# A change to a kernel

A Trainium2 kernel in raw Bass. Each change is traced through the code before it is run; then its result is given, and at the end why.

## The inputs

From the reference program:

~~~python
D_MODEL = 1024
BATCH = 1
SEQ = 512
DEPTH = 1
SB_HEADS = 8
SB_HEAD_DIM = 64
SB_WIDTH = SB_HEADS * SB_HEAD_DIM
MLA_HEADS = 8
MLA_NOPE_DIM = 64
MLA_ROPE_DIM = 32
MLA_V_DIM = 64
MLA_Q_RANK = 384
MLA_KV_RANK = 256
MLA_WIDTH = MLA_HEADS * MLA_V_DIM
MLA_QK_DIM = MLA_NOPE_DIM + MLA_ROPE_DIM
Q_BLOCK = 128
ROPE_BASE = 10000.0
EPS = 1e-6
SPLITS = (SB_WIDTH, SB_WIDTH, SB_WIDTH, SB_WIDTH,
          MLA_Q_RANK, MLA_KV_RANK, MLA_ROPE_DIM, MLA_WIDTH,
          D_MODEL, D_MODEL)
IN_WIDTH = int(sum(SPLITS))
SPLIT_POINTS = tuple(int(v) for v in np.cumsum(SPLITS)[:-1])
PLE_DIM = 256
MIX_WIDTH = D_MODEL
GDN_WIDTH = D_MODEL // 2
GDN_HEAD_DIM = 128
GDN_HEADS = GDN_WIDTH // GDN_HEAD_DIM
FOX_WIDTH = MIX_WIDTH - GDN_WIDTH
FOX_HEAD_DIM = 64
FOX_HEADS = FOX_WIDTH // FOX_HEAD_DIM
CONV_WIDTH = 4
CHUNK = 64
D_FF = -(-8 * D_MODEL // (3 * 256)) * 256
IN_SIZES = [3 * GDN_WIDTH, GDN_WIDTH, GDN_HEADS, GDN_HEADS, 3 * FOX_WIDTH, FOX_HEADS]
def setup_inputs(seed=0):
    out = dict(first_inputs(seed))
    for name, value in second_inputs(seed + 1).items():
        if name != "x":
            out[name + "_2"] = value
    return out
def setup_inputs(seed=0):
    import zlib
    import numpy as np
    out = dict(_drawn_inputs(seed))
    spreads = {}
    factors = {'b_ada': 7.882,
     'norm_gain': 8.0,
     'q_norm_gain': 8.0,
     'w_uq': 5.191,
     'kv_norm_gain': 8.0,
     'ple_norm_w_2': 3.625}
    for name, (base, spread) in spreads.items():
        noise = np.random.default_rng([zlib.crc32(name.encode()), seed]).standard_normal(out[name].shape)
        drawn = base * np.exp(spread * noise) if base else spread * noise
        out[name] = __import__('jax').numpy.asarray(drawn.astype(out[name].dtype))
    for name, factor in factors.items():
        out[name] = (out[name] * factor).astype(out[name].dtype)
    return out
~~~

## The kernel

This version passes the check below. Parts that the changes do not touch are left out, as marked.

~~~python
import math
from contextlib import ExitStack
import concourse.bass as bass
import numpy as np
from concourse import mybir
F32 = mybir.dt.float32
F32R = mybir.dt.float32r
I32 = mybir.dt.int32
BF16 = mybir.dt.bfloat16
ALU = mybir.AluOpType
ACT = mybir.ActivationFunctionType
AX = mybir.AxisListType
S = 512
D = 1024
NB = D // 128
# ... lines 16 to 26 left out
V_NG, V_BA, V_AN, V_FN, V_PN, V_LN = 0, 8, 32, 40, 48, 56
V_QN, V_KN, V_GN, V_CV = 64, 67, 69, 70
V_DT, V_FB, V_AL, V_N1 = 118, 119, 120, 121
NVEC = 129
# ... lines 31 to 54 left out
class Sig:
    def __init__(self, sem, keys, step=1):
        self.sem = sem
        self.at = {k: (n + 1) * step for n, k in enumerate(keys)}
    def __call__(self, key=0):
        return self.sem, self.at[key]
class Steps:
    def __init__(self, sem):
        self.sem, self.n = sem, 0
    def tick(self):
        self.n += 1
        return self.sem, self.n
# ... lines 67 to 69 left out
    def wait_ge(self, sem, value):
        if self.met.get(id(sem), 0) < value:
            self.met[id(sem)] = value
            self.eng.wait_ge(sem, value)
# ... lines 74 to 92 left out
def delta_banks():
# ... lines 94 to 98 left out
    at = {k: (n + 1) % 8 for n, k in enumerate(order)}
    at.update({("w", h): (6, 7, 0, 1)[h] for h in range(4)})
    at.update({("u", t): (3, 5, 4, 3)[t] for t in range(4)})
    return at
# ... lines 103 to 135 left out
def build(nc, w_all, cst_d, rc_d, gc_d, rm_d, vec_d, x_d, xn_d, c_d, pos_d, ada_d, p_d, out_d):
    PLAN = chunks()
    OFF, at = [], 0
    for _, _, kb, n in PLAN:
        OFF.append(at)
        at += 128 * kb * n
    PIDX = {c[:2]: i for i, c in enumerate(PLAN)}
    WCH = [i for i, c in enumerate(PLAN) if c[0] != "ada"]
# ... lines 144 to 148 left out
    top = ExitStack()
    with top:
        def sem(n):
            return top.enter_context(nc.semaphore(n))
        def sig(n, keys=(0,), step=1):
            return Sig(sem(n), keys, step)
        def sb(stack, name, shape, dt=F32):
            return stack.enter_context(nc.sbuf_tensor(name, shape, dt))
        PB = [top.enter_context(nc.psum_tensor(f"pb{i}", [128, 512], F32)) for i in range(8)]
        cst = sb(top, "cst", [128, NCST])
        vec = sb(top, "vec", [128, NVEC])
        rcst = sb(top, "rcst", [128, 3, 128], F32R)
        bcst = sb(top, "bcst", [128, 4, 128], BF16)
        mod = sb(top, "mod", [128, 24])
# ... lines 163 to 169 stand in the diff
        wlo = sb(top, "wlo", [128, NHL, 1024], F32R)
        sq = sb(top, "sq", [128, 2, S])
        ssq = sb(top, "ssq", [128, S])
        rsb = sb(top, "rsb", [128, S])
        tmpf = sb(top, "tmpf", [128, 2, S])
# ... lines 175 to 177 left out
        cosk, sink = (sb(one, n, [128, S]) for n in ("cosk", "sink"))
        gbt = sb(one, "gbt", [128, NB, S])
        krs = gbt[0:96, 5, :]
        hhi = sb(one, "hhi", [128, NB, S], F32R)
        hlo = sb(one, "hlo", [128, NB, S], F32R)
# ... lines 183 to 188 stand in the diff
            plo = sb(pre, "plo", [128, 2, S], F32R)
            adab = sb(pre, "adab", [128, 8, D])
            posi = sb(pre, "posi", [128, S], I32)
            ang = sb(pre, "ang", [128, S])
            rn = sb(pre, "rn", [128, S])
# ... lines 194 to 212 left out
        with ExitStack() as s5:
            mhi = sb(s5, "mhi", [128, NB, S], F32R)
            mlo = sb(s5, "mlo", [128, NB, S], F32R)
# ... lines 216 to 219 left out
        with ExitStack() as hs:
            hhi2 = sb(hs, "hhi2", [128, NB, S], F32R)
            hlo2 = sb(hs, "hlo2", [128, NB, S], F32R)
# ... lines 223 to 225 left out
        with ExitStack() as hs:
            hhi3 = sb(hs, "hhi3", [128, NB, S], F32R)
# ... lines 228 to 253 left out
        with ExitStack() as hs:
            hlo3 = sb(hs, "hlo3", [128, NB, S], F32R)
        k2.close()
        with ExitStack() as ff:
            hhi4 = sb(ff, "hhi4", [128, NB, S], F32R)
            ahi = sb(ff, "ahi", [128, FFB, S], F32R)
            hlo4 = sb(ff, "hlo4", [128, NB, S], F32R)
# ... lines 261 to 264 left out
        identB, mcB, msB, mgB = (bcst[:, i, :] for i in range(4))
        nonesR, triR, identR = (rcst[:, i, :] for i in range(3))
        eps_c, one_c, dk_c, hpi_c, eps2_c = (epsc[:, i:i + 1] for i in range(5))
# ... lines 268 to 271 left out
        l2rt = [tmpf[:, 0, :], tmpf[:, 1, :]] + [fPT5[:, k, :] for k in range(5)] + [fP5[:, 4, :]]
        EG = [fP5[:, h, :] for h in range(4)]
        SD = [sq[:, 0, :], sq[:, 1, :], cbt2[:, 0, :], cbt2[:, 1, :]]
        KD = [tmpf[:, 0, :], tmpf[:, 1, :], fPT5[:, 0, :], fPT5[:, 1, :]]
        xn = xT[:, :, :].rearrange("p a b -> p (a b)").rearrange("p (a b) -> p a b", a=4)
        turn = ssq[:, :].rearrange("p (a b) -> p a b", a=4)
        KDEC, VBN = gq[:, 4:8, :], gq[:, 8:12, :]
        pp_, sg_ = tmpf, ssq
# ... lines 280 to 285 left out
        def vc(i, p0=0, p1=128):
            return vec[p0:p1, i:i + 1]
# ... lines 288 to 300 left out
        def ada_slot(n):
            r = n % 12
            return adab[:, r, :] if r < 8 else gbt[:, 2 * r - 16:2 * r - 14, :].rearrange("p a b -> p (a b)")
        def weights_of(name, idx):
            i = PIDX[name, idx]
            _, _, kb, n = PLAN[i]
# ... lines 307 to 325 left out
        XIN = [sig(f"d_x{t}", step=16) for t in range(4)]
        XBACK = [sig(f"d_xx{b}", step=16) for b in range(NB)]
        RAWIN = [sig(f"d_raw{r}", range(r, len(PLAN), NRAW), 16) for r in range(NRAW)]
        ADAIN = [sig(f"d_ada{r}", (r, r + 12), 16) for r in range(12)]
# ... lines 330 to 342 left out
        SQ = sig("act_sq", [("c", k) for k in range(5)] + [("o", k) for k in range(16)] +
                 [(r, m) for r in "wd" for m in range(8)] + TAIL[:8])
        SQD = sig("dve_sq")
        SS = sig("dve_ss", [("c", k) for k in (1, 2, 4)] + [("o", k) for k in range(2, 17)] +
                 [(r, m) for r in "wd" for m in range(1, 8)] + [("p", m) for m in range(1, 7)])
# ... lines 348 to 358 stand in the diff
        SBQK, SBMIN, SBLN, SBMAX, SBHI, SBLO0, SBLO1, SBSUF = (
            sig(n, range(8)) for n in ("pe_sbqk", "dve_sbmin", "act_sbln", "dve_sbmax", "act_sbhi", "pool_sblo",
                                       "dve_sblo", "pe_sbsuf"))
        SBW = sig("act_sbw", [(h, b) for h in range(8) for b in range(3)])
# ... lines 363 to 407 left out
        def sync_program(e):
            S_ = Queue(e)
            loaded = [0]
            def load(upto):
                while loaded[0] < min(upto, len(PLAN)):
                    i = loaded[0]
                    if i >= NRAW:
                        name, idx = PLAN[i - NRAW][:2]
                        if name == "ada":
                            S_.wait_ge(*ADA(idx))
                        else:
                            S_.wait_ge(*WLO(WN[i - NRAW]))
                    _, _, kb, n = PLAN[i]
                    e.dma_start(raw[:, i % NRAW, 0:kb * n], w_all[OFF[i]:OFF[i] + 128 * kb * n].rearrange(
                        "(p n) -> p n", p=128)).then_inc(RAWIN[i % NRAW].sem, 16)
                    loaded[0] += 1
            def load_ada(n):
                if n >= 12:
                    S_.wait_ge(*ADA(n - 12))
                e.dma_start(ada_slot(n), ada_rows(n)).then_inc(ADAIN[n % 12].sem, 16)
# ... lines 428 to 442 stand in the diff
                load_ada(n)
            load(9)
            for m in range(8):
                S_.wait_ge(*ZPLE(m))
                e.dma_start(ple[128 * m:128 * m + 128, :], zs[:, m, :]).then_inc(PLST.sem, 16)
            load(len(PLAN))
# ... lines 449 to 455 left out
        def pool_program(e):
            G = Queue(e)
            def rope_sum(key, dst, j):
                buf = (tmpf, sq)[j % 2]
                if j:
                    G.wait_ge(*ROPED(j - 2 if j > 1 else "kr"))
                G.wait_ge(*ROPEX(key))
                G.wait_ge(*ROPEY(key))
                e.tensor_tensor(dst, buf[64:96, 0, :], buf[64:96, 1, :], ALU.add).then_inc(ROPED.sem, 1)
            def sb_low(h):
                G.wait_ge(*QZERO(1))
                G.wait_ge(*SBHI(h))
                if h > 1:
                    G.wait_ge(*ROPED("kr"))
                if h:
# ... lines 471 to 477 stand in the diff
            for r in range(2):
                if r:
                    G.wait_ge(*QZERO(0))
                e.memset(qp[64 - 64 * r:128 - 64 * r, :, :].rearrange("p (m r) n -> p m r n", r=2)[:, :, r, :], 0.0
                         ).then_inc(QZERO.sem, 1)
            G.wait_ge(*POS())
            e.tensor_copy(ang[:, :], posi[:, :]).then_inc(GPS.sem, 1)
            G.wait_ge(*GPS.tick())
            G.wait_ge(*CST())
            e.tensor_scalar(ang[:, :], ang[:, :], cst[:, O_COL:O_COL + 1], None, ALU.mult).then_inc(GPS.sem, 1)
            parts, rest = [], 2 * math.pi
            for _ in range(4):
# ... lines 490 to 492 left out
            for step_ in (2048.0, 1.0):
                G.wait_ge(*GPS.tick())
                e.tensor_scalar(rn[:, :], ang[:, :], 1 / (2 * math.pi * step_), 12582912.0, ALU.mult, ALU.add
                                ).then_inc(GPS.sem, 1)
                G.wait_ge(*GPS.tick())
                e.tensor_scalar(rn[:, :], rn[:, :], 12582912.0, None, ALU.subtract).then_inc(GPS.sem, 1)
                for pt in parts:
                    G.wait_ge(*GPS.tick())
                    e.tensor_scalar(rk[:, :], rn[:, :], -step_ * pt, None, ALU.mult).then_inc(GPS.sem, 1)
                    G.wait_ge(*GPS.tick())
                    e.tensor_tensor(ang[:, :], ang[:, :], rk[:, :], ALU.add).then_inc(GPS.sem, 1)
            lim = float(np.float32(3.1415925))
            G.wait_ge(*GPS.tick())
# ... lines 506 to 510 left out
            G.wait_ge(*ZA(3))
            G.wait_ge(*SBPV(3))
            for h in range(8):
                rope_sum(h, qc[64:96, h, :], h + 1)
            for m in range(8):
                G.wait_ge(*MG(m))
                e.dma_start(xT[:, m, :], x_d[m * 128:m * 128 + 128, :]).then_inc(XBACK[m].sem, 16)
            G.wait_ge(*NRM("r1"))
            G.wait_ge(*RSQ(("n12", "exp")))
# ... lines 520 to 522 left out
            G.wait_ge(*L2N(7))
            G.wait_ge(*GZ(3))
            G.wait_ge(*GC())
            for h in range(3):
                G.wait_ge(*VD(("nt", h)))
                e.tensor_tensor(v3(Y[:, h, :]), v3(NM[:, h, :]), c3_(G_LT, gcst), ALU.mult).then_inc(GPS.sem, 1)
                G.wait_ge(*GPS.tick())
                e.tensor_tensor(v3(Y[:, h, :]), c3_(O_IDENT), v3(Y[:, h, :]), ALU.subtract).then_inc(YI.sem, 1)
            for c in (1, 2):
                G.wait_ge(*VD(("s", c - 1)))
                e.tensor_tensor(v3(sg_[:, :]), v3(st2[:, c % 2, :]), EE[:, :, c:c + 1].to_broadcast([128, 4, 128]),
                                ALU.mult).then_inc(RG.sem, 1)
            G.wait_ge(*proj("up", FFB - 1))
            G.wait_ge(*PLST(7))
            for m in range(4):
                e.dma_start(plr[:, m, :], ple[128 * m:128 * m + 128, :]).then_inc(PLIN[m].sem, 16)
        def tensor_program(e):
            T = Queue(e)
            free = [[] for _ in range(8)]
            def mm(out, lhs, rhs, start, stop):
                return e.matmul(out, lhs, rhs, start=start, stop=stop, skip_group_check=True)
# ... lines 544 to 546 left out
            def mm3(out, lh, ll, rh, rl, start, stop):
                mm(out, lh, rl, start, False)
                mm(out, ll, rh, False, False)
                return mm(out, lh, rh, False, stop)
# ... lines 551 to 564 left out
            def project_group(chs, act, order=range(8), split=True, between=None):
                ah, al, key = act
                order = list(order)
                def high(name, idx, m, b, k):
# ... lines 569 to 576 left out
                    mm(PB[b][0:m, :], lo[:, k, 0:m], ah[:, k, :], k == order[0], False)
                    mm(PB[b][0:m, :], hi[:, k, 0:m], ah[:, k, :], False, False)
                def low(name, idx, m, b, k):
                    hi, lo, w = weights_of(name, idx)
                    T.wait_ge(*LO(key(k)))
                    t = mm(PB[b][0:m, :], hi[:, k, 0:m], al[:, k, :], False, k == order[-1])
                    if k == order[-1]:
                        t.then_inc(PROJ.sem, 1)
                for k in order:
                    if between is not None:
                        between(k)
                    if k == order[-1]:
                        for ch in chs:
                            high(*ch, k)
                            low(*ch, k)
                    else:
                        for ch in chs:
                            high(*ch, k)
                        for ch in chs:
                            low(*ch, k)
# ... lines 597 to 622 left out
            h1 = (hhi, hlo, act1)
            def turn_x(b):
                T.wait_ge(*DIAG())
                bank(4 + b % 4)
                for t_ in range(4):
                    t = mm(PB[4 + b % 4][:, 128 * t_:128 * t_ + 128], xn[:, t_, 128 * b:128 * b + 128], turn[:, t_, :],
# ... lines 629 to 634 stand in the diff
            for b in range(4):
                turn_x(b)
            project_group([("sbq", i, 128, i) for i in range(4)], h1, between=lambda k: turn_x(k + 3) if 0 < k < 5 else None)
            for m in range(4):
                free[m] = [QPE(2 * m + 1)]
# ... lines 640 to 673 left out
            def sb_qk(h):
# ... lines 675 to 678 left out
                for kb in KB_ORDER:
                    out = sb_out(h, kb)
                    bank(3 * (h % 2) + BK[kb])
                    mm(out, kp[:, h // 2, 128 * kb:128 * kb + 128], qp[:, h, 128 * kb:512], kb != 3, False)
                    t = mm(out[:, 0:128], identB, msB, False, False)
                t.then_inc(SBQK.sem, 1)
            def sb_suffix(h):
                i = h % 2
                T.wait_ge(*SBMAX(h))
                for kb in range(4):
                    mm(sb_out(h, kb)[:, 128 * (3 - kb):128 * (4 - kb)], cb(O_TRI if kb == 3 else O_NONES),
# ... lines 690 to 692 left out
                for kb in range(3):
                    for jb in range(kb, 3):
                        o = 128 * (jb - kb)
                        for src in (sph, spl):
                            t = mm(sb_out(h, kb)[:, o:o + LEN[jb]], triR if jb == kb else nonesR,
# ... lines 698 to 701 left out
            def sb_pv(pr):
# ... lines 703 to 705 left out
                for kb in range(4):
                    for i in range(2):
                        t = mm(PB[6][64 * i:64 * i + 64, 128 * kb:512],
# ... lines 709 to 1127 left out
            def last_sum(i):
# ... lines 1129 to 1132 left out
                e.matmul(PB[5 - i][:, c], ones, sq[:, 0, c], start=False, stop=True).then_inc(NRM.sem, 1)
# ... lines 1134 to 1145 left out
        def scalar_program(e):
# ... lines 1147 to 1150 left out
            def conv(name, idx=0, look=LOOK):
                while split_to[0] < min(PIDX[name, idx] + 1 + look, len(PLAN)):
                    i = split_to[0]
                    split_to[0] += 1
                    if PLAN[i][0] == "ada":
                        continue
                    w, n = WN[i], PLAN[i][2] * PLAN[i][3]
                    A.wait_ge(*RAW(i))
                    if w >= NHL:
                        A.wait_ge(*used(w - NHL))
                    copy(whi[:, w % NHL, 0:n], raw[:, i % NRAW, 0:n]).then_inc(WHI.sem, 1)
            def root(dst, b, n, key, bias=eps_c, scale=0.0):
                A.wait_ge(*NRM(key))
                e.activation(dst, PB[b][:, :], ACT.Ln, bias=bias, scale=1.0 / n).then_inc(RSQ.sem, 1)
                A.wait_ge(*RSQ((key, "ln")))
                e.activation(dst, dst, ACT.Exp, scale=-0.5, bias=scale).then_inc(RSQ.sem, 1)
            e.dma_start(pf[:, :, :], p_d.rearrange("(a p) n -> p a n", p=128)).then_inc(PIN.sem, 16)
            e.dma_start(vec[:, :], vec_d).then_inc(VEC.sem, 16)
            e.dma_start(cst[:, :], cst_d).then_inc(CST.sem, 16)
# ... lines 1170 to 1207 stand in the diff
                    conv("sbq", 3, 0)
            conv("sbq", 3)
            for m in range(4):
                A.wait_ge(*proj("sbq", m))
                for r in range(2):
                    copy(qp[64 * r:64 * r + 64, 2 * m + r, :], PB[m][64 * r:64 * r + 64, :], scale=0.125
# ... lines 1214 to 1222 left out
            A.wait_ge(*ACS.tick())
            e.activation(cosk[:, :], rn[:, :], ACT.Sin, scale=-1.0, bias=hpi_c).then_inc(TRIG.sem, 1)
# ... lines 1225 to 1230 left out
            def filler_a():
                for m in range(5):
                    conv(*(("cq", m) if m < 3 else ("ckv", m - 3)))
                    if m == 3:
                        yield
                        root(rsb[:, :], 6, 384, "cq")
# ... lines 1237 to 1239 left out
                    e.activation((ssq[:, :], sq[:, 1, :], sq[:, 0, :], ssq[:, :], sq[:, 0, :])[m], gbt[:, m, :], ACT.Square
# ... lines 1241 to 1246 left out
                root(rsb[:, :], 6, 256, "kv")
# ... lines 1248 to 1259 left out
            def sb_pre(h):
# ... lines 1261 to 1263 left out
                A.wait_ge(*ACS.tick())
                e.activation(x, x, ACT.Ln, bias=one_c).then_inc(SBLN.sem, 1)
# ... lines 1266 to 1315 left out
            for p_ in range(4):
                A.wait_ge(*proj("uk", 0, p_))
                copy(kc[0:64, 2 * p_, :], PB[p_][0:64, :], scale=qs).then_inc(KCA.sem, 1)
# ... lines 1319 to 1343 left out
            def filler_b():
                for m in range(8):
                    conv("gb", m)
                    if m == 2:
                        e.preload_act_table_set(SILU)
                        for k in range(8):
                            A.wait_ge(*(GAE(k) if k < 6 else GA67(k)))
                            e.activation(gax[:, k, :], gax[:, k, :], ACT.Tanh, scale=0.5).then_inc(TGA.sem, 1)
# ... lines 1352 to 1355 left out
                    if m == 7:
                        for k in range(4):
                            A.wait_ge(*ZA(k))
                            A.wait_ge(*GBK(k))
                            copy(hhi[:, k, :], zs[:, k, :]).then_inc(HI.sem, 1)
# ... lines 1361 to 1364 left out
            def comb_high(ks):
                A.wait_ge(*proj("gb", 7))
                for k in ks:
                    A.wait_ge(*COMB(k))
                    copy(hhi[:, 4 + k, :], zs[:, 4 + k, :]).then_inc(HI.sem, 1)
# ... lines 1370 to 1390 left out
            for m in range(9):
                if m < 8:
                    A.wait_ge(*GBE(m))
                    e.activation(gbt[:, m, :], gbt[:, m, :], ACT.Tanh, scale=0.5).then_inc(TGB.sem, 1)
# ... lines 1395 to 1403 left out
            for m in range(8):
# ... lines 1405 to 1408 left out
                copy(hhi2[:, m, :], xT[:, m, :], scale=sc8[:, 8 + m:9 + m]).then_inc(HI.sem, 1)
                if m > 1:
                    A.wait_ge(*SS(("o", 2 * m - 2)))
                e.activation(sq[:, 1, :] if m else ssq[:, :], xT[:, m, :], ACT.Square).then_inc(SQ.sem, 1)
# ... lines 1413 to 1419 left out
            e.activation(pr_[:, 1:2], vc(V_AL, 0, 96), ACT.Exp).then_inc(ALX.sem, 1)
            A.wait_ge(*LG1())
            e.activation(lg[:, :], lg[:, :], ACT.Exp).then_inc(ACS.sem, 1)
            A.wait_ge(*ACS.tick())
            e.activation(lg[:, :], lg[:, :], ACT.Ln, bias=one_c[0:96, :]).then_inc(LG2.sem, 1)
# ... lines 1425 to 1436 left out
            copy(nhi[:, :, :], nat[:, :, 0:4], scale=-1.0).then_inc(HI.sem, 1)
            A.wait_ge(*proj("fv", 3))
            for t_ in (0, 1, 3):
                copy(fv[:, t_, :], PB[t_][:, :], scale=nat[:, t_, 100:101]).then_inc(FV.sem, 1)
            def make_cb(h):
                A.wait_ge(*CBM(h))
                A.wait_ge(*SMMAX(("f", h - 2)))
                copy(cbt2[:, h % 2, :], PB[7][:, :], scale=-1.0).then_inc(CB.sem, 1)
# ... lines 1445 to 1495 left out
            for pr in PAIRS:
                A.wait_ge(*PD(("y", 6, pr)))
                copy(beside(Y, pr), blocks8(4 * pr + 1, 0), scale=-1.0).then_inc(AD.sem, 1)
# ... lines 1499 to 1505 left out
            for t_ in range(4):
# ... lines 1507 to 1511 left out
                A.wait_ge(*ACS.tick())
                e.activation(rso[:, t_, :], rso[:, t_, :], ACT.Ln, bias=eps_c, scale=1.0 / 128).then_inc(ACS.sem, 1)
                A.wait_ge(*ACS.tick())
                e.activation(rso[:, t_, :], rso[:, t_, :], ACT.Exp, scale=-0.5).then_inc(AD.sem, 1)
            def square(r, m):
# ... lines 1517 to 1519 left out
                e.activation((sq[:, 1 - m % 2, :]) if m else ssq[:, :], xT[:, m, :], ACT.Square).then_inc(SQ.sem, 1)
            def high(r, m, gain):
                A.wait_ge(*TXR((r, m)))
                copy(hhi4[:, m, :], xT[:, m, :], scale=vc(gain + m)).then_inc(HI.sem, 1)
# ... lines 1524 to 1533 left out
            root(rsb[:, :], 7, D, "ffn")
            e.preload_act_table_set(SILU)
            for j in range(FFB):
                conv("gt", j)
                A.wait_ge(*SCALED(("g", j)))
                e.activation(tmpf[:, j % 2, :], tmpf[:, j % 2, :], ACT.Silu).then_inc(SG.sem, 1)
                conv("up", j)
                A.wait_ge(*GU(j))
                copy(ahi[:, j, :], tmpf[:, j % 2, :]).then_inc(HI.sem, 1)
# ... lines 1543 to 1550 left out
            root(rsb[:, :], 7, D, "ple")
# ... lines 1552 to 1554 left out
            def gate(k):
                m, c = k[1], half(k)
                A.wait_ge(*SCALED(k))
                e.activation(tmpf[:, m % 2, c], tmpf[:, m % 2, c], ACT.Tanh, scale=0.5).then_inc(PGT.sem, 1)
            def gated(k):
# ... lines 1560 to 1563 left out
                e.activation(sq[:, 1 - m % 2, c] if m else ssq[:, :], xT[:, m, c], ACT.Square).then_inc(SQ.sem, 1)
                copy(xT[:, m, c], xT[:, m, c], scale=vc(V_LN + m)).then_inc(XSC.sem, 1)
            def last_root(i):
                c = slice(256 * i, 256 * i + 256)
                A.wait_ge(*NRM(f"fin{i}"))
                e.activation(sq[:, 1, c], PB[5 - i][:, c], ACT.Ln, bias=eps_c, scale=1.0 / D).then_inc(RSQ.sem, 1)
                A.wait_ge(*RSQ((f"fin{i}", "ln")))
                e.activation(sq[:, 1, c], sq[:, 1, c], ACT.Exp, scale=-0.5).then_inc(RSQ.sem, 1)
# ... lines 1572 to 1583 left out
            copy(xT[:, 7, 256:512], xT[:, 7, 256:512], scale=vc(V_LN + 7)).then_inc(XSC.sem, 1)
# ... lines 1585 to 1587 left out
        def vector_program(e):
            V = Queue(e)
            split_to = [0]
            def tt(out, a, b, op):
                return e.tensor_tensor(out, a, b, op)
            def stt(out, a, s, b, op0, op1):
                return e.scalar_tensor_tensor(out, a, s, b, op0, op1)
            def ada(n, w):
                V.wait_ge(*CIN())
# ... lines 1597 to 1604 stand in the diff
                    split_to[0] += 1
                    if PLAN[i][0] == "ada":
                        V.wait_ge(*RAW(i))
                        ada(PLAN[i][1], raw[:, i % NRAW, :])
                        continue
                    w, n = WN[i], PLAN[i][2] * PLAN[i][3]
                    V.wait_ge(*WHI(w))
                    tt(wlo[:, w % NHL, 0:n], raw[:, i % NRAW, 0:n], fr(whi[:, w % NHL, 0:n]), ALU.subtract
                       ).then_inc(WLO.sem, 1)
            def low(key, out, src, hi):
                V.wait_ge(*HI(key))
                tt(out, src, fr(hi), ALU.subtract).then_inc(LO.sem, 1)
# ... lines 1617 to 1622 stand in the diff
            e.memset(epsc[:, 4:5], EPS * EPS)
            e.memset(epsc[:, 3:4], math.pi / 2).then_inc(EPSR.sem, 1)
            for k in range(2):
# ... lines 1626 to 1657 stand in the diff
                conv("sbk", m)
                V.wait_ge(*proj("sbk", m))
                e.tensor_copy(kp[:, m, :], PB[4 + m][:, :]).then_inc(KPE.sem, 1)
            e.tensor_copy(bcst[:, 0, :], cb(O_IDENT))
            V.wait_ge(*RCF())
            for i in range(3):
                e.tensor_copy(bcst[:, i + 1, :], rcf[:, 128 * i:128 * i + 128])
# ... lines 1665 to 1673 left out
            def rope(key, j, b, tp):
                buf = (tmpf, sq)[j % 2]
# ... lines 1676 to 1680 left out
                e.stream_shuffle(r0, x, SWAP).then_inc(DVS.sem, 1)
                tt(r1, x, cosk[64:96, :], ALU.mult).then_inc(ROPEX.sem, 1)
                V.wait_ge(*DVS.tick())
                tt(r0, r0, sink[64:96, :], ALU.mult).then_inc(ROPEY.sem, 1)
            def latent_normed(key, lo_, n_, g_):
                V.wait_ge(*RSQ((key, "exp")))
                for m in range(n_):
                    k = lo_ + m
                    V.wait_ge(*SQ(("c", k)))
                    stt(gbt[:, k, :], gbt[:, k, :], vc(g_ + m), rsb[:, :], ALU.mult, ALU.mult).then_inc(CQN.sem, 1)
            def filler_a():
                for m in range(5):
# ... lines 1693 to 1699 left out
                    if m in (1, 2, 4):
                        if m == 2:
                            V.wait_ge(*SS(("c", 1)))
                        sum_in("c", m, sq[:, m % 2, :], ssq[:, :])
# ... lines 1704 to 1785 left out
            def softmax_norm(f, h):
                P, rs, i = weights_in(f, h), mrs if f == "m" else frs, h % 2
                V.wait_ge(*SMEXP((f, h)))
                e.reciprocal(rs[:, i, :], rs[:, i, :]).then_inc(DVS.sem, 1)
                V.wait_ge(*DVS.tick())
# ... lines 1791 to 1805 left out
            def fox_max(h):
# ... lines 1807 to 1811 left out
                for qi in QI_ORDER:
                    t = e.tensor_tensor_reduce(
                        out=fP[:, i, PO[qi]:PO[qi] + QN[qi]], in0=PB[3 * i + QB[qi]][:, QO[qi]:QO[qi] + QN[qi]],
                        in1=cbt2[:, i, 0:QN[qi]], scale=1.0, scalar=-3.0e38, op0=ALU.add, op1=ALU.max,
                        accum_out=fnm[:, i, qi:qi + 1])
# ... lines 1817 to 1828 left out
            def filler_b():
                for m in range(8):
# ... lines 1831 to 1833 left out
                    if m == 7:
                        for k in range(4):
                            low(("o", k), hlo[:, k, :], zs[:, k, :], hhi[:, k, :])
                    yield
                for m in range(8):
                    V.wait_ge(*proj("wa", m // 2, m % 2))
                    V.wait_ge(*TGA(m))
                    stt(gax[:, m, :], gax[:, m, :], 1.0, PB[WA_BANK[m]][:, :], ALU.add, ALU.mult).then_inc(WAE.sem, 1)
# ... lines 1842 to 1847 left out
            def comb(pr):
# ... lines 1849 to 1851 left out
                for k in ((), (), (0, 1, 2), (3,))[pr]:
                    low(("o", 4 + k), hlo[:, 4 + k, :], zs[:, 4 + k, :], hhi[:, 4 + k, :])
# ... lines 1854 to 1872 left out
                    comb(pr)
                    next(fb)
                else:
                    next(fb)
                    comb(pr)
# ... lines 1878 to 1885 stand in the diff
                    V.wait_ge(*proj("wb", m // 2, m % 2))
                    V.wait_ge(*TGB(m))
                    stt(gbt[:, m, :], gbt[:, m, :], 1.0, PB[m % 4][:, :], ALU.add, ALU.mult).then_inc(WBE.sem, 1)
                    V.wait_ge(*WBE(m))
                    tt(gbt[:, m, :], gbt[:, m, :], gax[:, m, :], ALU.add).then_inc(MG.sem, 1)
                if m:
                    low(("m", m - 1), mlo[:, m - 1, :], gbt[:, m - 1, :], mhi[:, m - 1, :])
                if m < 8:
                    conv("wb", m // 2)
            tt(sc8[:, 8:16], vec[:, V_N1:V_N1 + 8], vec[:, V_AN:V_AN + 8], ALU.mult).then_inc(G12.sem, 1)
# ... lines 1896 to 1898 left out
            for m in range(8):
# ... lines 1900 to 1903 left out
                stt(xT[:, m, :], PB[4 + m if m < 2 else (m - 2) % 4][:, :], mod[:, 16 + m:17 + m], xT[:, m, :], ALU.mult,
                    ALU.add).then_inc(TXR.sem, 1)
                V.wait_ge(*HI(("2", m)))
                stt(hlo2[:, m, :], xT[:, m, :], sc8[:, 8 + m:9 + m], fr(hhi2[:, m, :]), ALU.mult, ALU.subtract
                    ).then_inc(LO.sem, 1)
                if m:
                    if m > 1:
                        V.wait_ge(*SS(("o", 2 * m - 1)))
                    sum_in("o", 2 * m, sq[:, 1, :], ssq[:, :])
                    sum_in("o", 2 * m + 1, sq[:, 0, :], ssq2[:, :])
            V.wait_ge(*SS(("o", 15)))
            stt(ssq2[:, :], ssq[:, :], EPS, ssq2[:, :], ALU.mult, ALU.add).then_inc(SS.sem, 1)
            rs2 = ssq[:, :]
            conv("small")
            tt(pr_[:, 0:1], vc(V_DT, 0, 96), vc(V_FB, 0, 96), ALU.add).then_inc(DVS.sem, 1)
            V.wait_ge(*ALX())
            e.tensor_scalar(pr_[:, 1:2], pr_[:, 1:2], -1.0, None, ALU.mult)
            V.wait_ge(*DVS.tick())
            V.wait_ge(*proj("small"))
            V.wait_ge(*RSQ(("n12", "exp")))
            tt(rowt[0:96, :], PB[3][0:96, :], rs2[0:96, :], ALU.mult).then_inc(DVS.sem, 1)
            V.wait_ge(*DVS.tick())
            e.tensor_scalar(rowt[0:96, :], rowt[0:96, :], pr_[:, 0:1], s1c, ALU.add, ALU.mult).then_inc(ROW1.sem, 1)
            V.wait_ge(*ROW1())
            e.tensor_scalar(lg[:, :], rowt[0:96, :], 40.0, None, ALU.min).then_inc(LG1.sem, 1)
            for m in range(8):
# ... lines 1930 to 1932 left out
                if m < 4:
                    stt(fqo[:, m, :], PB[m if m < 3 else 7][:, :], 0.125, rs2, ALU.mult, ALU.mult).then_inc(FQK.sem, 1)
                else:
                    tt(fk[:, m - 4, :], PB[m][:, :], rs2, ALU.mult).then_inc(FQK.sem, 1)
                if m == 4:
                    V.wait_ge(*LG2())
                    tt(lg[:, :], lg[:, :], rowt[0:96, :], ALU.max).then_inc(DVS.sem, 1)
                    V.wait_ge(*DVS.tick())
                    e.tensor_scalar(lg[:, :], lg[:, :], pr_[:, 1:2], None, ALU.mult).then_inc(DVS.sem, 1)
                    V.wait_ge(*DVS.tick())
                    V.wait_ge(*RM())
                    e.tensor_tensor_scan(rowt[0:96, :], rmk[:, :], lg[:, :], 0.0, ALU.mult, ALU.add).then_inc(DVS.sem, 1)
                    V.wait_ge(*DVS.tick())
                    e.tensor_copy(rowt[96:128, :], rs2[96:128, :]).then_inc(DVS.sem, 1)
                    V.wait_ge(*DVS.tick())
# ... lines 1948 to 1951 left out
                    low(("r", 0), rlo[:, :], rowt[:, :], rhi[:, :])
                if m > 3:
                    V.wait_ge(*RSQ(("r1", "exp")))
                    for k in (2 * m - 8, 2 * m - 7):
                        stt(xT[:, k, :], xT[:, k, :], vc(V_N1 + k), rsb[:, :], ALU.mult, ALU.mult).then_inc(TX1B.sem, 1)
# ... lines 1957 to 1962 left out
            tt(cols[:, 1, :, :], nat[:, :, 0:4], nat[:, :, 32:36], ALU.add).then_inc(COL1.sem, 1)
            V.wait_ge(*HI(("n", 0)))
            stt(nlo[:, :, :], nat[:, :, 0:4], -1.0, fr(nhi[:, :, :]), ALU.mult, ALU.subtract).then_inc(LO.sem, 1)
# ... lines 1966 to 1970 left out
            def filler_q():
                for m in range(12):
# ... lines 1973 to 1980 left out
                    e.tensor_scalar(y, x[:, 3:S + 3], vc(V_CV + 4 * m + 3), None, ALU.mult).then_inc(DVS.sem, 1)
                    for j in range(3):
                        V.wait_ge(*DVS.tick())
                        t = stt(y, x[:, j:S + j], vc(V_CV + 4 * m + j), y, ALU.mult, ALU.add)
                        if j < 2:
                            t.then_inc(DVS.sem, 1)
# ... lines 1987 to 2031 left out
            for h in (0, 2):
# ... lines 2033 to 2040 left out
                if h:
                    V.wait_ge(*GC())
                    V.wait_ge(*VD(("nt", 3)))
                    tt(v3(Y[:, 3, :]), v3(NM[:, 3, :]), c3_(G_LT, gcst), ALU.mult).then_inc(DVS.sem, 1)
                    V.wait_ge(*DVS.tick())
# ... lines 2046 to 2071 left out
            def gated(t_):
# ... lines 2073 to 2075 left out
                stt(gzs[:, :, c], v3(PB[6 + t_ % 2][:, :]), vc(V_GN), gzs[:, :, c], ALU.mult, ALU.mult).then_inc(VD.sem, 1)
# ... lines 2077 to 2084 left out
            for c in range(1, 4):
# ... lines 2086 to 2095 left out
                if c < 3:
# ... lines 2097 to 2099 left out
                    tt(st2[:, (c + 1) % 2, :], sg_[:, :], PB[2 + c % 2][:, :], ALU.add).then_inc(VD.sem, 1)
# ... lines 2101 to 2107 left out
            def residual(r, m, b):
                tt(xT[:, m, :], xT[:, m, :], PB[b][:, :], ALU.add).then_inc(TXR.sem, 1)
            def gained(r, m, gain):
                V.wait_ge(*HI((r, m)))
                stt(hlo4[:, m, :], xT[:, m, :], vc(gain + m), fr(hhi4[:, m, :]), ALU.mult, ALU.subtract).then_inc(LO.sem, 1)
# ... lines 2113 to 2128 left out
            for j in range(FFB):
# ... lines 2130 to 2135 left out
                tt(s_, PB[2 * (j % 4)][:, :], rsb[:, :], ALU.mult).then_inc(SCALED.sem, 1)
# ... lines 2137 to 2140 left out
                tt(u_, PB[2 * (j % 4) + 1][:, :], rsb[:, :], ALU.mult).then_inc(SCALED.sem, 1)
# ... lines 2142 to 2153 left out
            def gate_in(k):
# ... lines 2155 to 2158 left out
                tt(tmpf[:, m % 2, c], PB[b][:, c], rsb[:, c], ALU.mult).then_inc(SCALED.sem, 1)
            def gate_out(k):
# ... lines 2161 to 2163 left out
                stt(s_, s_, 1.0, plr[:, m % 4, c], ALU.add, ALU.mult).then_inc(PGM.sem, 1)
                V.wait_ge(*PGM(k))
                tt(xT[:, m, c], xT[:, m, c], s_, ALU.add).then_inc(TXR.sem, 1)
# ... lines 2167 to 2188 left out
            tt(sq[:, 0, 256:512], xT[:, 7, 256:512], xT[:, 7, 256:512], ALU.mult).then_inc(SQD.sem, 1)
# ... lines 2190 to 2229 left out
def weights(a):
    w_in, w_in2 = a["w_in"][0], a["w_in_2"][0]
    at = np.cumsum([0, 512, 512, 512, 512, 384, 256, 32, 512, 1024, 1024])
# ... lines 2233 to 2244 left out
    ada = np.ascontiguousarray(a["w_ada"][0].T)
# ... lines 2246 to 2326 left out
~~~

## The check

Each version is built for the chip and then run in the instruction-level simulator with its race detector on. The run must end, and the outputs must be finite and agree with the reference within bounds. A version can fail by a data race, a semaphore race, a deadlock, NaN or inf, wrong values, a read of memory that it has not written, or a refusal by the build. The simulator fills memory that was never written with NaN and refuses most reads of bytes that still belong to an earlier tile.

## Change 1, to the kernel above

~~~diff
--- before.py
+++ after.py
@@ -163,7 +163,8 @@
         sc8 = sb(top, "sc8", [128, 16])
         epsc = sb(top, "epsc", [128, 5])
         rsx = sb(top, "rsx", [128, 4])
-        sb(top, "pad", [128, 28])
+        mod0 = sb(top, "mod0", [128, 24])
+        sb(top, "pad", [128, 4])
         xT = sb(top, "xT", [128, NB, S])
         raw = sb(top, "raw", [128, NRAW, 1024])
         whi = sb(top, "whi", [128, NHL, 1024], F32R)
@@ -183,6 +184,7 @@
         gst = ExitStack()
         cbt = sb(gst, "cbt", [128, D])
         junk = sb(gst, "junk", [128, D], BF16)
+        junk2 = rsb[:, :].bitcast(BF16)
         with ExitStack() as pre:
             pf = sb(pre, "pf", [128, 2, S])
             phi = sb(pre, "phi", [128, 2, S], F32R)
@@ -348,11 +350,10 @@
         ACS, DVS, GPS = Steps(sem("act_step")), Steps(sem("dve_step")), Steps(sem("pool_step"))
         CONST, EPSR, ANG, ROPE = (sig(n) for n in ("dve_const", "dve_eps", "pool_ang", "dve_rope"))
         TRIG = sig("act_trig", ("sin", "cos"))
-        XSQ, DIAG, XTR = sig("act_xsq", range(4)), sig("dve_diag"), sig("pe_xtr", range(NB))
+        XSQ, XSD, DIAG, XTR = sig("act_xsq", (0, 2)), sig("dve_xsq", (1, 3)), sig("dve_diag"), sig("pe_xtr", range(NB))
         RSQ = sig("act_rsqrt", [(k, s_) for k in ("x", "cq", "kv", "r1", "n12", *range(8), "ffn", "ple", "fin0", "fin1")
                                 for s_ in ("ln", "exp")])
         ADA = sig("dve_ada", range(24))
-        MODS = sig("dve_mods", range(NB))
         ZPLE = sig("act_zple", range(8))
         QZERO = sig("pool_qzero", (0, 1))
         QPE, KPE, SBV = sig("act_qp", range(8)), sig("dve_kp", range(4)), sig("act_sbv", range(4))
@@ -428,15 +429,12 @@
             load(1)
             for n in range(2):
                 load_ada(n)
-            load(2)
+            load(3)
             for t_ in range(4):
                 e.dma_start(xn[:, t_, :], xn_d[128 * t_:128 * t_ + 128, :]).then_inc(XIN[t_].sem, 16)
-            for n in range(2, 8):
-                load_ada(n)
-                if n in (2, 3, 4):
-                    load(n + 1)
-            load(6)
-            for n in range(8, 14):
+            for n in range(2, 14):
+                if n < 5:
+                    load(n + 2)
                 load_ada(n)
             load(7)
             for n in range(14, 16):
@@ -471,7 +469,7 @@
                     G.wait_ge(*SBSUF(h - 1))
                 e.tensor_tensor(spl[:, 0:896], sp[:, h % 2, 0:896], fr(sph[:, 0:896]), ALU.subtract).then_inc(SBLO0.sem, 1)
             e.dma_start(cbt[:, :], c_d.to_broadcast([128, D])).then_inc(CIN.sem, 16)
-            G.wait_ge(*MODS(7))
+            G.wait_ge(*ADA(15))
             e.dma_start(rcf[:, :], rc_d).then_inc(RCF.sem, 16)
             e.dma_start(posi[:, :], pos_d.to_broadcast([128, S])).then_inc(POS.sem, 16)
             G.wait_ge(*proj("pp", 1, 3))
@@ -629,6 +627,9 @@
                            True, True)
                 t.then_inc(XTR.sem, 1)
                 free[4 + b % 4] = [HI(("1", b))]
+            T.wait_ge(*EPSR())
+            for _ in range(20):
+                mm(PB[7][:, :], bcst[:, 0, :], bcst[:, :, :].rearrange("p a b -> p (a b)"), True, True)
             for m in range(8):
                 project("pp", m // 4, 128, m % 4, (phi, plo, lambda k: ("p", k)), n0=128 * (m % 4))
                 free[m % 4] = [ZPLE(m)]
@@ -1170,38 +1171,35 @@
             e.preload_act_table_set(EXPLN)
             def x_square(t_):
                 A.wait_ge(*XIN[t_]())
-                if t_ > 1:
-                    A.wait_ge(*XSQ(t_ - 2))
-                e.activation((sq, tmpf)[t_ % 2][:, :, :].rearrange("p a b -> p (a b)"), xn[:, t_, :], ACT.Square,
+                e.activation((sq, tmpf)[t_ // 2][:, :, :].rearrange("p a b -> p (a b)"), xn[:, t_, :], ACT.Square,
                              accum_out=rsx[:, t_:t_ + 1]).then_inc(XSQ.sem, 1)
             def modulated(b):
                 A.wait_ge(*XTR(b))
-                A.wait_ge(*MODS(b))
+                A.wait_ge(*ADA(2 * b + 1))
                 if b > 1:
                     A.wait_ge(*LO(("1", b - 2)))
                 for out in (tmpf[:, b % 2, :], hhi[:, b, :]):
-                    t = e.activation(out, PB[4 + b % 4][:, :], ACT.Identity, scale=sc8[:, b:b + 1], bias=mod[:, b:b + 1])
+                    t = e.activation(out, PB[4 + b % 4][:, :], ACT.Identity, scale=mod[:, 8 + b:9 + b], bias=mod[:, b:b + 1])
                 t.then_inc(HI.sem, 1)
             A.wait_ge(*PIN())
             for k in range(2):
                 copy(phi[:, k, :], pf[:, k, :]).then_inc(HI.sem, 1)
-            conv("pp", 1, 0)
             for m in range(8):
                 A.wait_ge(*proj("pp", m // 4, m % 4))
                 copy(zs[:, m, :], PB[m % 4][:, :], scale=0.5).then_inc(ZPLE.sem, 1)
-                if 0 < m < 5:
-                    x_square(m - 1)
-                if m == 3:
+                if m == 1:
+                    conv("pp", 1, 0)
                     conv("sbq", 0, 0)
-                if m == 6:
-                    conv("sbq", 1, 0)
-                if m == 4:
-                    A.wait_ge(*XSQ(3))
+                if m in (2, 4):
+                    x_square(m - 2 if m == 2 else 2)
+                if m == 5:
+                    A.wait_ge(*XSQ(2))
+                    A.wait_ge(*XSD(3))
                     A.wait_ge(*EPSR())
                     e.activation(rsx[:, :], rsx[:, :], ACT.Ln, bias=eps_c, scale=1.0 / D).then_inc(RSQ.sem, 1)
                     A.wait_ge(*RSQ(("x", "ln")))
                     e.activation(rsx[:, :], rsx[:, :], ACT.Exp, scale=-0.5).then_inc(RSQ.sem, 1)
-            conv("sbq", 2, 0)
+                    conv("sbq", 1, 0)
             for b in range(NB):
                 modulated(b)
                 if b == 0:
@@ -1597,8 +1595,13 @@
                 if n:
                     V.wait_ge(*ADA(n - 1))
                 at = n if n >= 16 else n // 2 + 8 * (n % 2)
-                e.tensor_tensor_reduce(out=junk[:, :], in0=w, in1=cbt[:, :], scale=1.0, scalar=0.0, op0=ALU.mult,
-                                       op1=ALU.add, accum_out=mod[:, at:at + 1]).then_inc(ADA.sem, 1)
+                e.tensor_tensor_reduce(out=junk[:, :], in0=w, in1=cbt[:, :], scale=vc(V_NG + at - 8) if 8 <= at < 16 else 1.0,
+                                       scalar=mod0[:, at:at + 1],
+                                       op0=ALU.mult, op1=ALU.add, accum_out=mod[:, at:at + 1]).then_inc(ADA.sem, 1)
+            def x_square(t_):
+                V.wait_ge(*XIN[t_]())
+                e.tensor_tensor_reduce(out=junk2[:, :], in0=xn[:, t_, :], in1=xn[:, t_, :], scale=1.0, scalar=0.0,
+                                       op0=ALU.mult, op1=ALU.add, accum_out=rsx[:, t_:t_ + 1]).then_inc(XSD.sem, 1)
             def conv(name, idx=0, look=LOOK):
                 while split_to[0] < min(PIDX[name, idx] + 1 + look, len(PLAN)):
                     i = split_to[0]
@@ -1617,6 +1620,7 @@
             def sum_in(r, k, src, dst):
                 V.wait_ge(*SQ((r, k)))
                 tt(dst, dst, src, ALU.add).then_inc(SS.sem, 1)
+            e.memset(bcst[:, :, :], 0.0)
             e.memset(epsc[:, 0:1], EPS)
             e.memset(epsc[:, 1:2], 1.0)
             e.memset(epsc[:, 2:3], math.log(128 ** -0.5))
@@ -1626,32 +1630,34 @@
                 low(("p", k), plo[:, k, :], pf[:, k, :], phi[:, k, :])
             conv("pp", 0, 0)
             V.wait_ge(*VEC())
-            e.tensor_scalar(sc8[:, 0:8], vec[:, V_BA + 8:V_BA + 16], 1.0, None, ALU.add).then_inc(DVS.sem, 1)
+            e.tensor_copy(mod0[:, 0:24], vec[:, V_BA:V_BA + 24]).then_inc(DVS.sem, 1)
             V.wait_ge(*DVS.tick())
-            for b in range(NB):
-                if b == 1:
+            stt(mod0[:, 8:16], mod0[:, 8:16], one_c, vec[:, V_NG:V_NG + 8], ALU.add, ALU.mult).then_inc(DVS.sem, 1)
+            V.wait_ge(*DVS.tick())
+            for n in range(16):
+                V.wait_ge(*ADAIN[n % 12](n))
+                ada(n, ada_slot(n))
+                if n == 1:
                     conv("pp", 1, 0)
-                if b == 2:
+                    conv("sbq", 0, 0)
+                    x_square(1)
+                    V.wait_ge(*XSD(1))
+                    x_square(3)
                     V.wait_ge(*CST())
                     V.wait_ge(*RSQ(("x", "exp")))
                     for t_ in range(4):
                         t = e.tensor_scalar(turn[:, t_, :], ident, rsx[:, t_:t_ + 1], None, ALU.mult)
                     t.then_inc(DIAG.sem, 1)
                     conv("sbq", 1, 0)
-                for n in (2 * b, 2 * b + 1):
-                    V.wait_ge(*ADAIN[n % 12](n))
-                    ada(n, ada_slot(n))
-                    if n == 4:
-                        conv("sbq", 2, 0)
-                if b == 2:
+                if n == 2:
                     low(("1", 0), hlo[:, 0, :], tmpf[:, 0, :], hhi[:, 0, :])
+                if n == 3:
+                    conv("sbq", 2, 0)
+                    low(("1", 1), hlo[:, 1, :], tmpf[:, 1, :], hhi[:, 1, :])
                     conv("sbq", 3, 0)
-                V.wait_ge(*ADA(2 * b + 1))
-                tt(mod[:, b:b + 1], mod[:, b:b + 1], vc(V_BA + b), ALU.add)
-                stt(sc8[:, b:b + 1], mod[:, 8 + b:9 + b], sc8[:, b:b + 1], vc(V_NG + b), ALU.add, ALU.mult
-                    ).then_inc(MODS.sem, 1)
-                if b > 1:
-                    low(("1", b - 1), hlo[:, b - 1, :], tmpf[:, (b - 1) % 2, :], hhi[:, b - 1, :])
+                if n > 4 and n % 2 == 0:
+                    k = n // 2 - 1
+                    low(("1", k), hlo[:, k, :], tmpf[:, k % 2, :], hhi[:, k, :])
             low(("1", 7), hlo[:, 7, :], tmpf[:, 1, :], hhi[:, 7, :])
             conv("sbq", 3)
             for m in range(4):
@@ -1878,8 +1884,6 @@
             for _ in fb:
                 pass
             V.wait_ge(*ADA(23))
-            tt(mod[:, 16:24], mod[:, 16:24], vec[:, V_BA + 16:V_BA + 24], ALU.add).then_inc(DVS.sem, 1)
-            V.wait_ge(*DVS.tick())
             e.tensor_scalar(mod[:, 16:24], mod[:, 16:24], 0.5, None, ALU.mult).then_inc(GATE.sem, 1)
             for m in range(9):
                 if m < 8:
~~~

### Trace

1. Hunks in order.
- `mod0` [128,24] is carved from `pad` (28 becomes 4).
- `junk2` is a BF16 view of `rsb`.
- `XSQ` keys become (0,2), `XSD` (1,3) is added, `MODS` goes.
- Sync: `load(3)` comes early, then loop n=2..13 interleaves `load(n+2)` for n<5.
- Pool: the wait becomes `ADA(15)`.
- PE: an `EPSR` wait, then 20 matmuls into PB[7] from `bcst`.
- ACT: `x_square` runs for t=0 and 2 only; `modulated` waits `ADA(2b+1)` and scales by `mod[:, 8+b]`; convs move.
- DVE: `ada` takes AP scale/scalar; a new `x_square`; `bcst` is zeroed; `mod0` is prepared; the b loop becomes an n loop of 16; the late +BA on `mod[:,16:24]` goes.

2. Space. 24+4 = 28 floats, so every following address is unchanged. `rsb` is 512 fp32 = 2048 bytes, viewed as 1024 bf16, which matches `xn[:, t_, :]` (8·512/4 = 1024). One semaphore leaves and one arrives.

3. Modulation algebra. `mod0[:, 0:24]` copies vec columns 8..31, ending exactly at V_AN=32. Then `mod0[:, 8:16] = (BA[8:16] + 1) * NG`. For n=1, at = 0+8 = 8, scale = vc(0), init mod0[:,8]: result NG0·dot + NG0·(1+BA8). The old value was (dot + 1 + BA8)·NG0, which is the same. For n=15, at = 7+8 = 15 and scale is vc(7). For n=14, at=7, scale 1.0, init BA7: the bias. For n=16..23, at=n, init BA[n], so the removed tt is replaced. `modulated` reads columns 8+b and b, matching.

4. Does `scalar` seed the accumulator, and may it and `scale` be [P,1] operands? `fox_max` passes `scalar=-3.0e38` with op1 max, which is a start value; with add, the old 0.0 was likewise a start value. Vector pointer scalars are allowed and two in one instruction must share a dtype (the Trainium skill, "VectorE: DVE Perf Modes"); both are fp32. Whether this builder entry point accepts an AP in both fields is not shown by printed lines, nor whether scale leaves the seed untouched. This remains the residual risk.

5. Visibility of `mod0`. The tensor_copy increments DVS and is waited on; the stt increments DVS and is waited on; only then does `ada(0)` run. `one_c` is memset before that copy on the in-order Vector queue, so the first DVS wait covers it. `vec` is covered by `VEC()`. In the tail the removed DVS increment and tick leave as a pair, and `V.wait_ge(*ADA(23))` stands before the 0.5 multiply.

6. Square sums. ACT: m=2 gives t=0 into `sq`, m=4 gives t=2 into `tmpf` (2//2=1). Distinct buffers, so the dropped `XSQ(t_-2)` wait is not needed. DVE: t=1, wait `XSD(1)`, t=3, both into `junk2`: the WAW is closed. At m=5 ACT waits XSQ(2)=2 and XSD(3)=2, then takes Ln over all four `rsx` columns; the four columns have been written. `modulated(0)` rewriting `tmpf` comes after that XSQ wait. A later `root(rsb...)` on ACT follows ACT's XSD(3) wait, so `junk2` writes are finished.

7. Could DVE waiting for `RSQ(("x","exp"))` at n=1 deadlock? ACT reaches m=5 after PE projects pp 5, which needs WLO of pp1; DVE does `conv("pp", 1, 0)` before that wait, and its high half is issued by ACT at m=1. PE's m=4 waits ZPLE(0), done at m=0. `ada(0)`, `ada(1)` need ADAIN 0 and 1, loaded first, and `cbt` from Pool's first DMA. Both engines' sbq0 conv needs raw chunk 2, from `load(3)`. DVE's x_squares need XIN only. XSD(3) is incremented before DVE blocks. No cycle.

8. Continue DVE. After DIAG it does sbq1, whose ACT half follows the exp at m=5; its raw is chunk 3, `load(4)` at sync n=2. At n=2, `low(("1",0))` needs HI of modulated(0): XTR(0) after DIAG, ADA(1) done. At n=3, sbq2's high half comes from ACT's `conv("sbq", 3, 0)` after modulated(0), which covers sbq2 and sbq3; raw 4 and 5 come from `load(5)` and `load(6)` at sync n=3 and 4. Should those loads wait on a WLO because NRAW is small, chunk 5 with three slots needs WLO of chunk 2, done at DVE n=1. Then `low(("1",1))` needs ADA(3), issued just before, and XTR(1) from the initial four turns.

9. Middle and last trips. n=6: k=2 needs ADA(5) and LO(("1",0)). n=8: k=3 needs ADA(7). n=14: k=6, slot 0, needs ADA(13). After the loop k=7 uses slot 1, ADA(15) complete. LO keys advance 0,1,2..7 in order. ACT's modulated(b) waits LO(b-2) before reusing the `tmpf` slot.

10. Sync at n=12,13 waits ADA(0), ADA(1), as before. `load(7)` can depend only on WLO of earlier chunks; all through sbq3 are done at DVE n=3, before DVE wants ADAIN for 14.

11. ACT hi-slot reuse: convs wait `used(w - NHL)`. sbq0 moved to m=1; should it need pp0 released, PE's first four pp projections start with free banks and need nothing further from ACT. No cycle.

12. Warm-up matmuls. `bcst` is zeroed before the epsc memsets, whose last one increments EPSR; Vector completes in queue order, so PE reads written zeros. Operands: bf16 [128,128] and [128,512], one 2 KiB bank. pp uses banks 0..3; turn_x(3) later overwrites PB[7] with start on the same PE queue, and matmuls complete in program order. DVE's later copies into `bcst` follow `proj("sbk", m)` waits, later PE work, so the WAR is ordered.

13. Pool's ADA(15). The old MODS(7) covered DVE work through low 5; ADA(15) on the same in-order engine covers low 6 as well. All sixteen `adab`/`gbt` reads are included. Where `rcf` lies is left out, but the guarantee is not weaker. All printed uses of `MODS` are removed, and printed `sc8` reads use columns 8..15 only.

14. Weighing: no unordered access or cycle was found. The riskiest new access is `rsx` columns 1 and 3, written by DVE and read by ACT, closed by `A.wait_ge(*XSD(3))`. The residual doubt is AP acceptance in `tensor_tensor_reduce`, a build refusal if anything. The forecast is a pass.

Verdict before the run: it passes the check (chance of passing: 82 in 100).

### Result

The version deadlocked.

~~~text
DeadlockException: Deadlock detected!
simulate(): machine quiescent with 20 timeline(s) still parked — deadlock:
  core 0 I-2184: parked on SemWait { wait: SyncWait { sync_type: semaphore, id: 145, ant_name: Some("w_hi"), wait_mode: sem_ge_imm, wait_value: Some(1), wait_reg: None }, receive_overhead_ns: 7 }
  core 0 I-4282: parked on SemWait { wait: SyncWait { sync_type: semaphore, id: 146, ant_name: Some("w_lo"), wait_mode: sem_ge_imm, wait_value: Some(1), wait_reg: None }, receive_overhead_ns: 12 }
  core 0 I-486: parked on SemWait { wait: SyncWait { sync_type: semaphore, id: 166, ant_name: Some("dve_ada"), wait_mode: sem_ge_imm, wait_value: Some(16), wait_reg: None }, receive_overhead_ns: 8 }
  core 0 I-62: parked on SemWait { wait: SyncWait { sync_type: semaphore, id: 146, ant_name: Some("w_lo"), wait_mode: sem_ge_imm, wait_value: Some(1), wait_reg: None }, receive_overhead_ns: 0 }
  core 0 I-656: parked on SemWait { wait: SyncWait { sync_type: semaphore, id: 147, ant_name: Some("pe_proj"), wait_mode: sem_ge_imm, wait_value: Some(1), wait_reg: None }, receive_overhead_ns: 8 }
[cut]
~~~

## Trying a fix

The change removes ACT's `conv("pp", 1, 0)` from before the `pp` loop and places it in `if m == 1`. At m=0 ACT waits `proj("pp", 0, 0)`: `pe_proj` at least 1. That projection needs the first low half, `w_lo` 1. Its subtraction on DVE, in `conv("pp", 0, 0)`, waits `w_hi` 1, which only ACT's later `conv` would raise. The cycle is ACT, PE, DVE, ACT. The other `w_lo` 1 wait is likely Sync's `load(n + 2)`; `dve_ada` 16 is Pool's `ADA(15)`, behind blocked DVE. The message is cut after five of 20 waits. A repair must split chunk 0 on ACT before the loop. `conv("pp", 0, 0)` there suffices, because index m // 4 first needs chunk `pp` 1 at m=4; its moved conversion and that of `sbq` 0 can stay at m=1.

~~~diff
--- before.py
+++ after.py
@@ -1185,4 +1185,5 @@
             for k in range(2):
                 copy(phi[:, k, :], pf[:, k, :]).then_inc(HI.sem, 1)
+            conv("pp", 0, 0)
             for m in range(8):
                 A.wait_ge(*proj("pp", m // 4, m % 4))
~~~

ACT now raises `w_hi` to 1 before waiting for `pe_proj`, so DVE, PE and Sync can proceed. `split_to` makes the call at m=1 resume with `pp` 1, leaving the count and order of increments unchanged. The later `sbq` conversions precede the DVE waits that need them. The remaining risk is a race or a wrong value, such as the pointer `scale` and `scalar` in `ada`, that the early stop hid; the traced orders make passing likely. Chance of passing: 85 in 100.

The patched version passed the check.

The pass confirms that splitting `pp` 0 ahead of the loop ends the deadlock, and shows no second fault behind it; the patched version was not run on a chip. The patch cures the fault. It gives up no part of the change: the moved conversions of `pp` 1 and `sbq` 0 stay at m=1. The forecast's risk from the pointer `scale` and `scalar` did not materialize. That Sync holds a `w_lo` wait remains a guess, since `NRAW` is left out. PE's wait for `w_lo` in `project` stands in left-out lines too, and the message names no engines; its waits for `w_lo` 1 fit that reading.

## Why change 1 failed

The rule comes from the code: a producer's increment may not sit behind a wait that depends on it. Before the change, ACT's `conv("pp", 1, 0)` stood ahead of its first projection wait, and its `while` loop converted every chunk up to the named one, so `pp` 0 was covered as well. A chip would hang too (not run), since the Trainium skill's page "Debugging Trainium Hangs" lists unsatisfiable waits as a cause.

The trace in hindsight. Step 7 went wrong. It says PE's pp 5 "needs WLO of pp1" and that the high half is "issued by ACT at m=1", then concludes "No cycle". It began at the sixth projection (m=5) and never asked who converts `pp` 0 for the first. Tracing trip m=0 by hand shows it: `A.wait_ge(*proj("pp", m // 4, m % 4))` precedes every `conv` that the change leaves ACT for these chunks.

Step 11 repeats the error: "need nothing further from ACT" is false, since the first projection needs the high weights of `pp` 0 from ACT and, through `WHI`, its low ones from DVE. Steps 8 to 10 assume progress that never occurs in the failing version.

Step 4's doubt about the pointer operands does not materialize: the patched version keeps them and passes.

To carry over. When a cumulative conversion call moves behind a wait, list every chunk it used to convert, and run the loop's first trip on each engine to see who produces the first chunk.
